# A change to a kernel

A Trainium2 kernel in raw Bass. Each change is traced through the code before it is run; then its result is given, and at the end why.

## The inputs

From the reference program:

~~~python
D_MODEL = 1024
BATCH = 1
SEQ = 512
DEPTH = 1
DEC_BATCH = 8
DEC_SEQ = 8
PAST_LEN = 4096
PAGE_SIZE = 128
HEAD_DIM = 64
N_HEADS_DIFF = 4
DIFF_V_DIM = 2 * HEAD_DIM
N_HEADS_DIL = 8
DIL_PAIRS = ((128, 1), (512, 4), (2048, 16))
WINDOW_MAX = 2048
Q_BLOCK = 128
D_FF = -(-8 * D_MODEL // (3 * 256)) * 256
ROPE_THETA = 10000.0
NORM_EPS = 1e-6
SUBLN_EPS = 1e-5
Q_A_COLS = N_HEADS_DIFF * 2 * HEAD_DIM
V_A_COLS = N_HEADS_DIFF * DIFF_V_DIM
QKV_B_COLS = N_HEADS_DIL * HEAD_DIM
QKV_COLS = 2 * Q_A_COLS + V_A_COLS + 3 * QKV_B_COLS
MIX_WIDTH = V_A_COLS + QKV_B_COLS
SPLIT_POINTS = (Q_A_COLS, 2 * Q_A_COLS, 2 * Q_A_COLS + V_A_COLS,
                2 * Q_A_COLS + V_A_COLS + QKV_B_COLS, 2 * Q_A_COLS + V_A_COLS + 2 * QKV_B_COLS)
SCALE = HEAD_DIM ** -0.5
kernel_name = "hymba_diff_dilated_decode_step"
_drawn_inputs = setup_inputs
def setup_inputs(seed: int = 0) -> dict:
    key = jax.random.key(seed)
    ks = jax.random.split(key, 24)
    f32 = jnp.float32
    n_pages = PAST_LEN // PAGE_SIZE
    n_pool = (5 * DEC_BATCH * n_pages + 3) // 4
    w_buf = min(WINDOW_MAX, PAST_LEN)
    def nrm(k, shape, scale=1.0):
        return scale * jax.random.normal(k, shape, f32)
    page_table = jax.random.permutation(ks[4], n_pool)[:DEC_BATCH * n_pages].reshape(DEC_BATCH, n_pages).astype(jnp.int32)
    return {
        "x_prompt": nrm(ks[0], (BATCH, SEQ, D_MODEL)),
        "x_sample": nrm(ks[1], (DEC_BATCH, DEC_SEQ, D_MODEL)),
        "cache_k_diff": nrm(ks[2], (DEPTH, n_pool, PAGE_SIZE, N_HEADS_DIFF, 2 * HEAD_DIM)),
        "cache_v_diff": nrm(ks[3], (DEPTH, n_pool, PAGE_SIZE, N_HEADS_DIFF, DIFF_V_DIM)),
        "page_table": page_table,
        "state_k_win": nrm(ks[5], (DEPTH, DEC_BATCH, w_buf, N_HEADS_DIL, HEAD_DIM)),
        "state_v_win": nrm(ks[6], (DEPTH, DEC_BATCH, w_buf, N_HEADS_DIL, HEAD_DIM)),
        "norm_attn_g": 1.0 + nrm(ks[7], (DEPTH, D_MODEL), 0.01),
        "w_in": nrm(ks[8], (DEPTH, D_MODEL, QKV_COLS), D_MODEL ** -0.5),
        "lambda_q1": nrm(ks[9], (DEPTH, HEAD_DIM), 0.1),
        "lambda_k1": nrm(ks[10], (DEPTH, HEAD_DIM), 0.1),
        "lambda_q2": nrm(ks[11], (DEPTH, HEAD_DIM), 0.1),
        "lambda_k2": nrm(ks[12], (DEPTH, HEAD_DIM), 0.1),
        "subln_g": 1.0 + nrm(ks[13], (DEPTH, DIFF_V_DIM), 0.01),
        "w_out": nrm(ks[14], (DEPTH, MIX_WIDTH, D_MODEL), MIX_WIDTH ** -0.5),
        "norm_ffn_g": 1.0 + nrm(ks[15], (DEPTH, D_MODEL), 0.01),
        "w_gate": nrm(ks[16], (DEPTH, D_MODEL, D_FF), D_MODEL ** -0.5),
        "w_up": nrm(ks[17], (DEPTH, D_MODEL, D_FF), D_MODEL ** -0.5),
        "w_down": nrm(ks[18], (DEPTH, D_FF, D_MODEL), D_FF ** -0.5),
        "norm_final_g": 1.0 + nrm(ks[19], (D_MODEL,), 0.01),
    }
def setup_inputs(seed=0):
    import zlib
    import numpy as np
    out = dict(_drawn_inputs(seed))
    spreads = {}
    factors = {'norm_attn_g': 5.638,
     'lambda_q1': 6.487,
     'lambda_k1': 8.0,
     'subln_g': 38.311,
     'norm_ffn_g': 32.178,
     'norm_final_g': 31.997,
     'lambda_q2': 8.0,
     'lambda_k2': 8.0}
    for name, (base, spread) in spreads.items():
        noise = np.random.default_rng([zlib.crc32(name.encode()), seed]).standard_normal(out[name].shape)
        drawn = base * np.exp(spread * noise) if base else spread * noise
        out[name] = __import__('jax').numpy.asarray(drawn.astype(out[name].dtype))
    for name, factor in factors.items():
        out[name] = (out[name] * factor).astype(out[name].dtype)
    return out
~~~

## The kernel

This version passes the check below. Parts that the changes do not touch are left out, as marked.

~~~python
import math
import numpy as np
import concourse.bass as bass
from concourse import mybir
F32 = mybir.dt.float32
F32R = mybir.dt.float32r
I32 = mybir.dt.int32
ALU = mybir.AluOpType
ACT = mybir.ActivationFunctionType
AX = mybir.AxisListType
ds = bass.ds
P = 128
D = 1024
KT = D // P
SEQ, DB, DT = 512, 8, 8
# ... lines 16 to 18 left out
NBLK = 5
ROWS = [P, P, P, P, NS]
PAST, PAGE, NPAGES, NPOOL = 4096, 128, 32, 320
WBUF, QKVB = 2048, 512
# ... lines 23 to 46 left out
def constants():
    c = np.zeros((P, C_END), np.float32)
    pos = np.concatenate([np.arange(SEQ), PAST + np.arange(NS) % DT]).astype(np.float32)
# ... lines 50 to 59 left out
    t, second, b = p % DT, p // 16 % 2, p // DT % 4
    for g in range(3):
        n = 4 if g < 2 else 2
        k, e = np.arange(32 * n) // n, np.arange(32 * n) % n
        keys = 16 * (32 * b[:, None] + k) + 4 * g + e if g < 2 else 16 * (96 + k) + 8 + 4 * e + b[:, None]
        c[:, C_LW + P * g:C_LW + P * g + 32 * n] = log_count(WBUF + t[:, None] - keys)
    same = t[:, None] == np.arange(32)[None, :] % DT
    c[:, C_SEL:C_SEL + 32] = same
    c[:, C_SEL + 32:C_SEL + 64] = np.where(same, 0, NEG)
    col = np.arange(MINI_W) - (NS - 2 * DT)
    own = (col[None, :] // DT == second[:, None]) & (col[None, :] >= 0)
    new = t[:, None] - col[None, :] % DT
    c[:, C_MINI:C_MINI + MINI_W] = np.where(own & (new >= 0), 0, NEG)
    c[:, C_MINI + MINI_W:C_MINI + 2 * MINI_W] = np.where(own, log_count(new), NEG)
    c[:, C_FLAGS] = p % 16 >= DT
# ... lines 75 to 77 left out
ITEMS = 2 * DB // 2
QUADS = [8] * 4 + [3] * 4
FIRST = [sum(QUADS[:it]) for it in range(ITEMS)]
KSLOTS = sum(QUADS)
LAG = 8
SLOTS = KSLOTS + LAG + 1
SCOLS = PAST + 2 * NS
WCOLS = WPAGES * P + NS
DENS = 2 * 9 + 4 * 9
def item_of(q):
    it = max(i for i in range(ITEMS) if FIRST[i] <= q)
    return it, q - FIRST[it]
def pages_of(q):
    it, g = item_of(q)
    return 2 if it >= 4 and g == 2 else 4
def is_last(q):
    it, g = item_of(q)
    return g == QUADS[it] - 1
def has_k(t):
    return 0 <= t < KSLOTS
def has_v(t):
# ... lines 99 to 104 stand in the diff
    return 9 * (it % 2) if it < 4 else 18 + 9 * (it - 4)
def half_of(it, g):
    return g // 4 if it < 4 else g // 2
def exps_at(t, i):
    for it in range(ITEMS):
        t0 = FIRST[it] + QUADS[it]
# ... lines 111 to 142 left out
def page_numbers():
    n, out = 0, {}
    for t in range(KSLOTS):
        for i in range(8):
            if i % 4 < pages_of(t):
# ... lines 148 to 151 left out
def x_order():
    out = []
    for t in range(SLOTS):
        for i in range(8):
# ... lines 156 to 159 left out
            if i == 6 and has_v(t - 1) and is_last(t - 1 - LAG):
                out.append(("o", item_of(t - 1 - LAG)[0]))
# ... lines 162 to 165 left out
def z_order():
    out = []
    for t in range(SLOTS):
        for i in range(8):
            if i == 4 and has_k(t) and is_last(t):
                out.append(("n", item_of(t)[0]))
# ... lines 172 to 201 left out
def ring_of(t):
    return 1 if t < KSLOTS else (t - KSLOTS) % 3
def key_load(q, i):
    return i | 1 if q >= FIRST[4] and pages_of(q) == 4 else i
def landings():
    seen, k_lands, v_lands = [[0] * 8 for ring in range(3)], {}, {}
    for q in range(KSLOTS):
        for i in range(8):
            if i % 4 < pages_of(q):
                seen[0][i] += key_load(q, i) == i
# ... lines 212 to 218 stand in the diff
    return k_lands, v_lands
K_LANDS, V_LANDS = landings()
PAIRS = FT // 2
BLOCK_OF = ((1, 0), (2, 3))
def product_no(n, j):
# ... lines 224 to 242 left out
def half_end(t, h):
    return PAGE_NO[t, 4 * h + pages_of(t) - 1] + 1
def build(nc, ins, outs):
    from contextlib import ExitStack
    ctx = ExitStack()
    with ctx:
# ... lines 249 to 253 left out
        def at(name, shape, offset, dt=F32):
            return nc.alloc_sbuf_tensor_at(name, shape, dt, offset=offset)
        ident = at("ident", [P, P], region(512))
# ... lines 257 to 273 left out
        pt_sb = at("pt_sb", [P, 16, 32], region(2048))
# ... lines 275 to 322 left out
        KR = region(16384)
        k_ring = at("k_ring", [P, 8, 512], KR)
        VR = region(16384)
        v_ring = at("v_ring", [P, 2, 4, 512], VR)
# ... lines 327 to 330 left out
        t_ring = at("t_ring", [P, 2, 4, 512], KT0)
        SB = region(4 * SCOLS)
        s_sb = at("s_sb", [P, SCOLS], SB)
# ... lines 334 to 412 left out
        ps = psum("ps", 8)
# ... lines 414 to 416 left out
        S = ps[:, 2, :]
        Z = [ps[:, 3, :], ps[:, 6, :]]
        X, Y, O = ps[:, 4, :], ps[:, 5, :], ps[:, 7, :]
# ... lines 420 to 436 left out
        x_full, x_free, y_full, y_free = sem("x_full"), sem("x_free"), sem("y_full"), sem("y_free")
# ... lines 438 to 441 left out
        k_landed = [sem(f"k_landed{i}") for i in range(8)]
        v_landed = [sem(f"v_landed{i}") for i in range(8)]
        t_landed = [sem(f"t_landed{i}") for i in range(8)]
# ... lines 445 to 451 left out
        pv_half = [sem("pv_half0"), sem("pv_half1")]
# ... lines 453 to 486 left out
        sk = ins["state_k_win"].rearrange("l b (p i) h d -> (l b) p i (h d)", i=16)
        sv = ins["state_v_win"].rearrange("l b (p i) h d -> (l b) p i (h d)", i=16)
        C_OUT, C_DOWN, C_ALL = 24, 32, 32 + 16
        N_CONST = 8
        def norm_bank(u, blk, q):
            if u < NBLK:
                return (tr_ps[:, q], main_ps[:, q], main_ps[:, 2 + q])[blk % 3]
            return (main_ps[:, q], main_ps[:, 2 + q], tr_ps[:, q])[blk % 2 if blk < 4 else 2]
# ... lines 495 to 506 stand in the diff
            return state[b, :, 4 * g + k, :] if pages_of(q) == 4 else state[b, 96:P, 8 + 4 * k:12 + 4 * k, :]
        def raw_count(n, par):
            return n * 8 + (16 - 8 * par)
        def state_pair(state, q, i):
            it, g = item_of(q)
# ... lines 512 to 514 left out
        def _(sp):
# ... lines 516 to 523 left out
            COPIES = 4
            rows = (WBUF - DT) // COPIES
            def shift_window(name, b, q):
                src = ins["state_" + name].rearrange("l b r h d -> (l b) r (h d)")
                dst = outs[name + "_sample"].rearrange("l b r h d -> (l b) r (h d)")
                sp.dma_start(dst[ds(b, 1), q * rows:(q + 1) * rows, :], src[ds(b, 1), DT + q * rows:DT + (q + 1) * rows, :])\
# ... lines 530 to 532 left out
            def load_x(blk):
                src = x_rows[:, blk, :] if blk < 4 else ins["x_sample"].rearrange("b t d -> (b t) d")
                sp.dma_start(x[0:ROWS[blk], blk, :], src).then_inc(x_in[blk], 16)
            for blk in range(NBLK):
                load_x(blk)
                if blk == 0:
                    sp.dma_start(g_rows[:, :], ins["norm_attn_g"].partition_broadcast(P)).then_inc(norm_in[0], 16)
                    sp.dma_start(ident[:, :], consts[:, C_ID:C_ID + P]).then_inc(norm_in[0], 16)
# ... lines 541 to 555 left out
            def c_chunk(n, j, cols, src):
# ... lines 557 to 559 left out
                sp.dma_start(c_raw[:, j, 0:cols * P].rearrange("p (k c) -> p k c", c=P), src).then_inc(w_landed[j], 16)
            ids = {}
            def load_page(keys, q, i):
                it, g = item_of(q)
                h, k = divmod(i, 4)
                n = pages_of(q)
                if it < 4:
                    if k == 0 and g % 2 == 0:
                        first = (2 * it + h) * NPAGES + 4 * g
                        ids[keys, h] = nc.values_load_multi_w_load_instructions(
# ... lines 570 to 577 stand in the diff
                    elif it >= 4:
                        src = state_pair(sk, q, i)
# ... lines 580 to 587 stand in the diff
                        last, h = t - 1, i // 4
                        sp.wait_ge(kt_done, PAGE_NO[last, i] + 1 if i % 4 < pages_of(last) else half_end(last, h))
                    load_page(True, t, i)
            def load_values(t, h):
                if t == KSLOTS:
                    sp.wait_ge(kt_done, half_end(KSLOTS - 1, h))
                elif t == KSLOTS + 1:
                    sp.wait_ge(pv_half[h], t - LAG - 1)
                elif t == KSLOTS + 2:
                    sp.wait_ge(scored if h else half_scored, KSLOTS)
# ... lines 598 to 606 stand in the diff
            def store_k(n):
                T = tile_of(n)
                sp.wait_ge(y_free, Y_NO["t", n] + 1)
                name = "k_diff_prompt" if T < 4 else "k_win_prompt"
                dst = outs[name].rearrange("l o (b p) h d -> p (l o b) (h d)", p=P)
                sp.dma_start(dst[:, :, (T % 4) * P:(T % 4 + 1) * P], k_stage[:, n % 2, :, :]).then_inc(k_stored[n % 2], 16)
            def store_group(g):
                s, keys = g // 2, g % 2 == 0
                sp.wait_ge(y_free, Y_NO["g", g] + 1)
                name, src, done = ("k", ks[:, :], ks_stored) if keys else ("v", v_s[:, s, :], v_stored)
                if s == 0:
                    sp.dma_start(outs[name + "_diff_sample"].rearrange("l b t h d -> (l b t) (h d)"), src).then_inc(done, 16)
                else:
                    dst = outs[name + "_win_sample"].rearrange("l b t h d -> (l b) t (h d)")
                    for b in range(DB):
                        sp.dma_start(dst[b, WBUF - DT:WBUF, :], src[b * DT:(b + 1) * DT, :]).then_inc(done, 16)
                if not keys:
                    dst = outs["v_diff_prompt" if s == 0 else "v_win_prompt"]
                    sp.dma_start(dst.rearrange("l o (b p) h d -> p (l o b) (h d)", p=P),
                                 v_tok[:, :, 512 * s:512 * s + 512]).then_inc(done, 16)
            def load_w_out(half, k):
                sp.dma_start(wo_sb[:, half, k:k + 2, :], w_out[:, k:k + 2, 512 * half:512 * half + 512]).then_inc(wo_in, 16)
# ... lines 629 to 664 left out
            load_values(LAG, 0)
            load_values(LAG, 1)
            for i in range(4):
                load_keys(1, i)
            for t in range(SLOTS):
                for i in range(8):
# ... lines 671 to 676 left out
                    if i == 0 and has_v(t - 1) and t < KSLOTS:
                        load_values(t, 1)
                    if i == 6 and has_v(t) and t + 1 < KSLOTS:
                        load_values(t + 1, 0)
                    if (t, i) == (KSLOTS - 1, 1):
                        load_values(KSLOTS, 0)
                    if (t, i) == (KSLOTS - 1, 4):
                        load_values(KSLOTS + 2, 0)
                        load_values(KSLOTS, 1)
                    if (t, i) == (KSLOTS - 1, 6):
                        load_values(KSLOTS + 1, 0)
                    if (t, i) == (KSLOTS, 0):
                        load_values(KSLOTS + 2, 1)
                        load_values(KSLOTS + 1, 1)
                    if i == 6 and t >= KSLOTS and has_v(t + 3):
                        load_values(t + 3, 0)
                        if not has_v(t + 4):
                            load_pair(1, 1, 0, w_up, True)
                    if (t, i) == (KSLOTS + 1, 1):
                        sp.wait_ge(e_t, KT)
                        load_pair(0, 0, 0, w_gate, True)
            sp.wait_ge(pv_items, ITEMS)
            load_x(4)
            def load_both(i, name, b):
# ... lines 701 to 786 left out
        def _(pe):
            def norm_transposes(u, blk):
# ... lines 789 to 794 left out
                for kt in range(KT):
                    src = xn if u < NBLK else xn2
# ... lines 797 to 817 left out
            def turn_tokens(n):
                T = tile_of(n)
                if kind_of(n) == 1:
                    pe.wait_ge(rope_done, rope_no(n + 1))
                    src = kT[:, T, :]
                else:
                    pe.wait_ge(feat_copied, 2 * n + 2)
                    src = feat[:, n % 2, 0:SEQ]
# ... lines 826 to 830 left out
            def turn_group(g):
                s, keys = g // 2, g % 2 == 0
# ... lines 833 to 837 left out
                for f in range(4):
                    src = (k_s if keys else vT_s)[:, 4 * s + f, :]
# ... lines 840 to 885 left out
            def turn_head(g):
# ... lines 887 to 890 left out
                pe.wait_ge(x_free, X_NO["h", g])
# ... lines 892 to 894 left out
            def main(p):
# ... lines 896 to 920 left out
                else:
                    e = p - ATTN
                    u, half = divmod(e, 2)
# ... lines 924 to 933 left out
            def out_tile(m, kk):
# ... lines 935 to 940 left out
                for k in (2 * kk, 2 * kk + 1):
                    w = slice(k * P, k * P + P)
                    if m == 0:
                        pe.wait_ge(x_free, X_NO["h", k] + 1)
# ... lines 945 to 950 left out
            def turn_back_prompt(m):
# ... lines 952 to 956 left out
                for blk in range(4):
                    last = nc.tensor.transpose(Y[:, blk * P:(blk + 1) * P], y_prompt[:, m % 2, blk * P:(blk + 1) * P],
                                               ident[:, :])
# ... lines 960 to 970 left out
            def score_keys(t, h):
                it, g = item_of(t)
                n = pages_of(t)
# ... lines 974 to 984 left out
                                                kt_sb[:, 4 * h:4 * h + n, c:c + 32], start=r % 2 == 0, stop=r % 2 == 1)
                last.then_inc(scored if h else half_scored, 1)
            def turn_probs(t):
                it, g = item_of(t - LAG)
                n = pages_of(t - LAG)
# ... lines 990 to 998 stand in the diff
                pe.wait_ge(exp_done, EXP_NO[it, 8] + 1)
                pe.wait_ge(x_free, X_NO["m", t])
                nc.tensor.transpose(X[0:NS, 0:P], s_sb[:, mini0(it):mini0(it) + NS], ident[:, :]).then_inc(x_full, 1)
# ... lines 1002 to 1019 stand in the diff
            def weigh_new_values(t):
                it = item_of(t - LAG)[0]
                s = it // 4
                pe.wait_ge(x_free, X_NO["m", t] + 1)
                pe.wait_ge(y_free, Y_NO["g", 2 * s + 1] + 1)
                for h in range(2):
                    for f in range(4):
                        last = nc.tensor.matmul(O[32 * f:32 * f + 32, P * h:P * h + P], ptm[:, 32 * f:32 * f + 32],
                                                v_s[:, s, f * P:(f + 1) * P], start=False, stop=True, skip_group_check=True)
                last.then_inc(pv_items, 1)
            def sample_out(k0):
                for k in range(k0, k0 + 4):
                    for h in range(2):
                        last = nc.tensor.matmul(Z[1][NS * h:NS * h + NS, :], oT_s[:, k, :], wo_sb[:, h, k, :],
# ... lines 1034 to 1039 left out
            def multiply(n, par, j):
# ... lines 1041 to 1049 left out
                elif j == 4:
                    pe.wait_ge(u2_kept, n + 1)
                elif j == 5:
                    pe.wait_ge(p7_kept, n + 1)
                elif j == 6:
# ... lines 1055 to 1061 left out
            def turn_output(it):
                pe.wait_ge(o_scaled, it + 1)
                pe.wait_ge(x_free, X_NO["o", it])
                nc.tensor.transpose(X[:, 0:P], o_row[:, :], ident[:, :]).then_inc(x_full, 1)
# ... lines 1066 to 1072 left out
            for t in range(SLOTS):
                for i in range(8):
                    if i == 4 and has_v(t):
                        turn_probs(t)
                    if i == 4 and has_k(t) and is_last(t):
                        score_new_keys(item_of(t)[0])
                    if i == 6 and has_v(t) and is_last(t - LAG):
# ... lines 1080 to 1120 left out
            def tok_transposes(src, m_done):
                for blk in range(NBLK):
                    r = ROWS[blk]
                    dst = tr_ps[0:r, 0, blk * P:(blk + 1) * P] if blk < 4 else tr_ps[0:r, 1, 0:P]
# ... lines 1125 to 1136 left out
            pe.wait_ge(x_free, len(X_NO))
# ... lines 1138 to 1187 left out
        def _(act):
# ... lines 1189 to 1204 left out
            def split_hi(n):
# ... lines 1206 to 1208 left out
                nc.scalar.activation(w_hi[:, n % 2, :], w_raw[:, n % 3, :], ACT.Copy).then_inc(w_hi_done, 1)
            def copy_tile(n, c):
# ... lines 1211 to 1216 left out
                if c and kind_of(n) == 2:
                    nc.scalar.activation(vT_s[:, tile_of(n), :], M[1][:, SEQ - HALF:HALF], ACT.Copy).then_inc(vs_saved, 1)
                nc.scalar.activation(feat[:, n % 2, c * HALF:(c + 1) * HALF], M[c][:, 0:HALF], ACT.Copy).then_inc(feat_copied, 1)
# ... lines 1220 to 1228 left out
            def evac_tokens(n):
                T = tile_of(n)
                act.wait_ge(y_full, Y_NO["t", n] + 1)
                src = Y.rearrange("p (b c) -> p b c", b=4)
                if kind_of(n) == 1:
                    if T >= 2:
                        act.wait_ge(k_stored[n % 2], 16 * (T // 2))
                    dst = k_stage[:, n % 2, :, :]
                else:
                    dst = v_tok[:, 0:4, T * P:(T + 1) * P]
                nc.scalar.activation(dst, src, ACT.Copy).then_inc(y_free, 1)
            def evac_group(g):
# ... lines 1241 to 1243 left out
                dst = ks[:, :] if g % 2 == 0 else v_s[:, g // 2, :]
                nc.scalar.activation(dst, Y[0:NS, :], ACT.Copy).then_inc(y_free, 1)
# ... lines 1246 to 1253 left out
            def evac_weights(u, c):
# ... lines 1255 to 1258 left out
                nc.scalar.activation(probT[:, u % 2, c, 0:n], Z[c][:, 0:n], ACT.Copy).then_inc(z_free[c], 1)
            def evac_out(T):
                act.wait_ge(pv_done, 4 * T + 4)
                nc.scalar.activation(oT[:, T, :], Y, ACT.Copy).then_inc(y_free, 1)
            def main(p):
# ... lines 1264 to 1281 left out
                elif p >= NORM:
# ... lines 1283 to 1294 left out
                    if r == 12:
                        act.wait_ge(hhi_done, 2 * (NBLK + 3))
                        for kh in range(2):
                            k = slice(4 * kh, 4 * kh + 4)
                            nc.scalar.activation(b1_h[:, k, :], h2[:, k, 0:HALF], ACT.Copy).then_inc(b1_high, 1)
# ... lines 1300 to 1307 left out
                else:
# ... lines 1309 to 1311 left out
                    u, half = divmod(e, 2)
# ... lines 1313 to 1339 left out
            def mix(g):
                act.wait_ge(scores_done, 4 * g + 4)
                act.wait_ge(x_full, X_NO["h", g] + 1)
                nc.scalar.activation(mix_h[:, g, :], X, ACT.Copy, scale=g_sub8 if g < 4 else 1.0).then_inc(mix_hi, 1)
            def out_split_hi(n):
# ... lines 1345 to 1348 left out
                elif n == 25:
                    act.wait_ge(masked, UNITS)
                nc.scalar.activation(o_hi[n % 2][:, :].rearrange("p (k c) -> p k c", c=P),
                                     wo_sb[:, m // 4, :, m % 4 * P:m % 4 * P + P], ACT.Copy).then_inc(w_hi_done, 1)
            def copy_out(m):
# ... lines 1354 to 1356 left out
                nc.scalar.activation(y_prompt[:, m % 2, :], M[m % 2], ACT.Copy).then_inc(e_copied, 1)
            def fetch_q(it):
                if it == 0:
                    act.wait_ge(q_zero, 2)
                else:
                    act.wait_ge(z_full[1], Z_NO["n", it - 1] + 1)
                    act.wait_ge(scored, FIRST[it])
                act.wait_ge(rope_s_done, 4 if it < 4 else rope_no(16))
                t0, col = 4 * (it // 4), 2 * DT * (it % 4)
                src = q_s[:, t0:t0 + 4, col:col + 2 * DT].rearrange("p f (h t) -> p h f t", h=2)
                for b in range(4):
                    for r in range(4 if it else 2):
                        nc.scalar.activation(q_st[32 * b:32 * b + 32, :, :, r, DT * b:DT * b + DT], src[32 * r:32 * r + 32],
                                             ACT.Copy)
                nat = q_nat[:, :, :].rearrange("p f (h c t) -> p h c f t", h=2, c=2)
                for c in range(2):
                    s = slice(64 * c, 64 * c + 64)
                    last = nc.scalar.activation(nat[s, :, c], src[s], ACT.Copy)
                last.then_inc(q_ready, 1)
            def evac_probs(t):
                q = t - LAG
# ... lines 1378 to 1389 stand in the diff
                if it:
                    act.wait_ge(pv_items, it)
                nc.scalar.activation(ptm[:, :], X[0:NS, 0:P], ACT.Copy).then_inc(x_free, 1)
            def exps(it, c):
                act.wait_ge(bias_done, it + 1)
                if 2 <= it < 4:
                    act.wait_ge(den_sum, it - 1)
                half, k = divmod(c, 4)
                if c == 8:
                    part, bias = s_sb[:, mini0(it):mini0(it) + NS], new_bias[:, it:it + 1]
# ... lines 1400 to 1406 stand in the diff
                        part = s_sb[:, at0:at0 + 512 * n].rearrange("p (g m) -> p g m", m=512)[:, :, P * k:P * k + P]
                nc.scalar.activation(part, part, ACT.Exp, scale=SCALE, bias=bias,
                                     accum_out=s_den[:, den0(it) + c:den0(it) + c + 1]).then_inc(exp_done, 1)
            def high_a(n, par):
                act.wait_ge(raw_in[par], raw_count(n, par))
                nc.scalar.activation(a_h[:, :, :], g_raw[:, par, :, 0:P], ACT.Copy).then_inc(form_high, 1)
            def high_s2(n):
                act.wait_ge(form_sum, sum_no(n, "S2"))
                nc.scalar.activation(s2_h[:, :, :], s2_t[:, :, :], ACT.Copy).then_inc(form_high, 1)
            def high_s3(n):
                act.wait_ge(form_sum, sum_no(n, "S3"))
                nc.scalar.activation(s3_h[:, :, :], s3_t[:, :, :], ACT.Copy).then_inc(form_high, 1)
            def high_s1(n):
                act.wait_ge(form_sum, sum_no(n, "S1"))
                nc.scalar.activation(s1_h[:, :, :], s1_t[:, :, :], ACT.Copy).then_inc(form_high, 1)
            def high_a22(n, par):
                act.wait_ge(raw_in[par], raw_count(n, par))
                nc.scalar.activation(a22_h[:, :, :], lhs(par, 1, 1), ACT.Copy).then_inc(form_high, 1)
            def high_s4(n):
                act.wait_ge(form_sum, sum_no(n, "S4"))
                nc.scalar.activation(s4_h[:, :, :], s2_t[:, :, :], ACT.Copy).then_inc(form_high, 1)
            PROMPT, SAMPLES = slice(0, SEQ - HALF), slice(SEQ - HALF, HALF)
            def high_t(t, form, cols):
                act.wait_ge(t_sum, t_sum_no(form, cols is SAMPLES))
                nc.scalar.activation(t[0][:, :, cols], t[2][:, :, cols], ACT.Copy).then_inc(t_high, 1)
            def high_b22(cols):
                act.wait_ge(hhi_done, 4 * NBLK if cols is SAMPLES else 2 * (NBLK + 4))
                nc.scalar.activation(b22[0][:, :, cols], h2[:, 4:8, HALF + cols.start:HALF + cols.stop], ACT.Copy)\
                    .then_inc(t_high, 1)
            def keep(n, par, j, dst, done):
                act.wait_ge(prod_done, product_no(n, j))
                nc.scalar.activation(dst[:, par, :], ps[:, BANKS[par][2 if j == 3 else 0], 0:HALF], ACT.Copy).then_inc(done, 1)
            def c_split_hi(n, j, half, width):
                act.wait_ge(w_landed[j], half * 16 - 240)
                act.wait_ge(w_used, n - 1)
                act.wait_ge(w_lo_done, n - 1)
                nc.scalar.activation(c_hi[j][:, 0:width], c_raw[:, j, 0:width], ACT.Copy).then_inc(w_hi_done, 1)
# ... lines 1444 to 1538 left out
            def high_act(q, j):
                act.wait_ge(prod_done, product_no(2 * PAIRS - 1, j))
                act.wait_ge(a_done, q + 1)
                nc.scalar.activation(a_hi[q][:, :, :], a[:, q, :, :], ACT.Copy).then_inc(ahi_done, 1)
# ... lines 1543 to 1564 left out
            def copy_e(e, j, chunks, first=False):
# ... lines 1566 to 1568 left out
                nc.scalar.activation(y_feat[:, j, :].rearrange("p (c n) -> p c n", c=2), main_ps[:, 2 * j:2 * j + 2, 0:HALF],
                                     ACT.Copy).then_inc(e_copied, 1)
# ... lines 1571 to 1581 left out
            def squares(cols, sums):
                for blk in range(NBLK):
# ... lines 1584 to 1588 left out
                    at0 = 2 * NBLK if sums is ss else 0
                    nc.scalar.activation(y_junk[0:r, cols], x[0:r, blk, cols], ACT.Square,
                                         accum_out=sums[0:r, at0 + blk:at0 + blk + 1]).then_inc(sumsq_done, 1)
# ... lines 1592 to 1602 left out
            for blk in (1, 3):
                nc.scalar.activation(xg_rows(blk), xg_rows(blk), ACT.Copy, scale=rstd[:, blk:blk + 1]).then_inc(y_scaled_act, 1)
        @block.vector
        def _(dve):
# ... lines 1607 to 1616 left out
            def norm_rows(u, blk):
# ... lines 1618 to 1621 left out
                dst, gain = (xn, g_rows) if u < NBLK else (xn2, g_ffn)
# ... lines 1623 to 1647 left out
            def rope(n):
                T = tile_of(n)
                dst, dst_s = (kT, k_s) if kind_of(n) else (qT, q_s)
# ... lines 1651 to 1658 left out
                V.tensor_tensor(dst[:, T, :], feat[:, n % 2, 0:SEQ], rot[:, 0:SEQ], ALU.add).then_inc(rope_done, 1)
# ... lines 1660 to 1699 left out
            def main(p):
# ... lines 1701 to 1724 left out
                elif p >= ATTN:
                    e = p - ATTN
                    u, half = divmod(e, 2)
# ... lines 1728 to 1741 left out
            def mix(g):
                dve.wait_ge(mix_hi, g + 1)
                hi = mix_h[:, g, :].bitcast(F32)
                if g < 4:
                    V.scalar_tensor_tensor(out=mix_l[:, g, :], in0=X, scalar=g_sub8, in1=hi, op0=ALU.mult, op1=ALU.subtract)\
                        .then_inc(x_free, 1)
                else:
                    V.tensor_tensor(mix_l[:, g, :], X, hi, ALU.subtract).then_inc(x_free, 1)
# ... lines 1750 to 1756 left out
            def turn_page(t, i):
                if not has_k(t) or i % 4 >= pages_of(t):
                    return
                at_load = key_load(t, i)
                dve.wait_ge(k_landed[at_load], K_LANDS[t, at_load])
                if t:
                    dve.wait_ge(scored if i >= 4 else half_scored, t)
                V.transpose(kt_sb[:, i, :], k_ring[:, i, :]).then_inc(kt_done, 1)
            def fetch_first_q():
                dve.wait_ge(q_zero, 2)
                dve.wait_ge(rope_s_done, 4)
                src = q_s[:, 0:4, 0:2 * DT].rearrange("p f (h t) -> p h f t", h=2)
                for b in range(4):
                    for r in (2, 3):
                        last = V.tensor_copy(q_st[32 * b:32 * b + 32, :, :, r, DT * b:DT * b + DT], src[32 * r:32 * r + 32])
                last.then_inc(q_ready_dve, 1)
            def keep_new_scores(t):
                it = item_of(t)[0]
                pair, s = it % 4, it // 4
                dve.wait_ge(z_full[1], Z_NO["n", it] + 1)
                if t >= LAG:
                    dve.wait_ge(x_full, X_NO["p", t] + 1)
                c = mini0(it)
                m = s * MINI_W + (NS - 2 * DT) - 2 * DT * pair
                V.tensor_tensor_reduce(out=s_sb[:, c:c + NS], in0=Z[1][:, 0:NS], in1=mini_mask[:, m:m + NS], scale=1.0,
                                       scalar=-3e38, op0=ALU.add, op1=ALU.max, accum_out=turned[:, 32:33]).then_inc(z_free[1], 1)
            def keep_scores(t):
                it, g = item_of(t)
                n = pages_of(t)
                dve.wait_ge(scored, t + 1)
                if t >= LAG:
                    dve.wait_ge(x_full, X_NO["p", t] + 1)
                if it == 4 and g == 0:
# ... lines 1790 to 1796 stand in the diff
                                                  op0=ALU.add, op1=ALU.max, accum_out=g_max[:, k, g:g + 1])
                last.then_inc(s_evac, 1)
            def blocks(a):
                return a.rearrange("p (k t) -> p k t", t=DT)
            def find_bias(it):
                dve.wait_ge(s_evac, FIRST[it] + QUADS[it])
                dve.wait_ge(z_free[1], Z_NO["n", it] + 1)
                V.tensor_reduce(top4, g_max[:, :, 0:QUADS[it]], AX.X, ALU.max).then_inc(top_step, 1)
                dve.wait_ge(top_step, 3 * it + 1)
                V.tensor_tensor(blocks(wide), top4.unsqueeze(2).to_broadcast([P, 4, DT]), blocks(sel_neg), ALU.add)\
# ... lines 1807 to 1810 left out
                V.tensor_reduce(row_max, turned, AX.X, ALU.max).then_inc(row_max_done, 1)
# ... lines 1812 to 1820 left out
                V.tensor_reduce(bias4[it % 2], blocks(spread_t), AX.X, ALU.add).then_inc(bias_done, 1)
            def sum_weights(it):
# ... lines 1823 to 1826 left out
                V.tensor_tensor(blocks(spread), den4.unsqueeze(2).to_broadcast([P, 4, DT]), blocks(sel), ALU.mult)\
# ... lines 1828 to 1831 left out
                V.tensor_reduce(s_sum, spread_t, AX.X, ALU.add).then_inc(den_step, 1)
                dve.wait_ge(den_step, 4 * it + 4)
                V.tensor_tensor(s_sum, s_sum, s_den[:, c0 + 8:c0 + 9], ALU.add).then_inc(den_sum, 1)
            def scale_output(it):
# ... lines 1836 to 1844 left out
                V.tensor_scalar(o_row[:, :], O[:, 0:P], s_fac[:, 0:1], None, ALU.mult).then_inc(o_first, 1)
                dve.wait_ge(o_first, it + 1)
                V.scalar_tensor_tensor(out=o_row[:, :], in0=O[:, P:2 * P], scalar=s_fac[:, 1:2], in1=o_row[:, :],
                                       op0=ALU.mult, op1=ALU.add).then_inc(o_scaled, 1)
            def write_output(it):
                dve.wait_ge(x_full, X_NO["o", it] + 1)
                V.tensor_copy(o_row[:, :], X[:, 0:P]).then_inc(x_free, 1)
                dve.wait_ge(x_free, X_NO["o", it] + 1)
# ... lines 1853 to 1875 left out
            def low(n, form, dst, src, high):
                dve.wait_ge(form_high, form_no(HIGHS, n, form))
                V.tensor_tensor(dst[:, :, :], src, high[:, :, :].bitcast(F32), ALU.subtract).then_inc(form_low, 1)
# ... lines 1879 to 1917 left out
            V.tensor_reduce(lam_sum, lam_prod[:, :, :], AX.X, ALU.add).then_inc(lam_step, 1)
# ... lines 1919 to 1932 left out
            for t in range(SLOTS):
                for i in range(8):
# ... lines 1935 to 1949 left out
                    if (t, i) == (KSLOTS + 7, 1):
                        dve.wait_ge(pv_half[1], KSLOTS - 2)
                        dve.wait_ge(hhi_done, 2 * (NBLK + 4))
                        sum_t3(PROMPT)
                    if (t, i) == (KSLOTS + 7, 3):
                        dve.wait_ge(pv_half[1], KSLOTS - 1)
# ... lines 1956 to 2134 left out
def kernel(**inputs):
# ... lines 2136 to 2142 left out
    for name, a in arrays.items():
        ins[name[3:]] = nc.dram_tensor(name, a.shape, mybir.dt.from_np(a.dtype), kind="ExternalInput").ap()
    for name, shape in _OUTS:
        outs[name] = nc.dram_tensor(f"out_{name}", shape, F32, kind="ExternalOutput").ap()
# ... lines 2147 to 2149 left out
~~~

## The check

Each version is built for the chip and then run in the instruction-level simulator with its race detector on. The run must end, and the outputs must be finite and agree with the reference within bounds. A version can fail by a data race, a semaphore race, a deadlock, NaN or inf, wrong values, a read of memory that it has not written, or a refusal by the build. The simulator fills memory that was never written with NaN and refuses most reads of bytes that still belong to an earlier tile.

## Change 1, to the kernel above

~~~diff
--- before.py
+++ after.py
@@ -99,6 +99,9 @@
     return 0 <= t - LAG < KSLOTS
 def col0(it, g):
     return 512 * g + (0 if it < 4 else WCOLS * ((it - 4) % 3))
+def part0(q, k):
+    it, g = item_of(q)
+    return col0(it, g) + (P * k if pages_of(q) == 4 else 64 * (2 * (k % 2) + k // 2))
 def mini0(it):
     return PAST + NS * (it % 2) if it < 4 else col0(it, 0) + WPAGES * P
 def den0(it):
@@ -212,7 +215,7 @@
                 k_lands[q, i] = 16 * seen[0][i]
     for q in range(KSLOTS):
         for i in range(8):
-            if i % 4 < pages_of(q):
+            if i < 2 or pages_of(q) == 4:
                 here = seen[ring_of(q + LAG)]
                 here[i] += 1
                 v_lands[q, i] = 16 * here[i]
@@ -495,12 +498,20 @@
         block = ctx.enter_context(nc.Block())
         def place_values(queue, q, i, src):
             h, k = divmod(i, 4)
-            n = pages_of(q)
-            if n == 4:
-                src = src.rearrange("(b j) c -> j b c", b=4)
-            rows, ring = slice(k, 32 * n, n), ring_of(q + LAG)
+            rows, ring = slice(k, P, 4), ring_of(q + LAG)
             dst = (k_ring[rows, 4 * h:4 * h + 4, :], v_ring[rows, h, :, :], t_ring[rows, h, :, :])[ring]
-            queue.dma_start(dst, src).then_inc((k_landed, v_landed, t_landed)[ring][i], 16)
+            queue.dma_start(dst, src.rearrange("(b j) c -> j b c", b=4))\
+                .then_inc((k_landed, v_landed, t_landed)[ring][i], 16)
+        def place_state(queue, q, h, x):
+            it, g = item_of(q)
+            b, ring = 2 * (it - 4) + h, ring_of(q + LAG)
+            if pages_of(q) == 4:
+                dst = (k_ring[:, 4 * h + x, :], v_ring[:, h, x, :], t_ring[:, h, x, :])[ring]
+                queue.dma_start(dst, sv[b, 32 * x:32 * x + 32, 4 * g:4 * g + 4, :])\
+                    .then_inc((k_landed, v_landed, t_landed)[ring][4 * h + x], 16)
+            else:
+                src = sv[b:b + 2, 96:P, 8 + 4 * x:12 + 4 * x, :].rearrange("h j b c -> h j (b c)")
+                queue.dma_start(v_ring[x:P:2, 0, :, :].rearrange("p b c -> p (b c)"), src, max_dma_last_dim=None).then_inc(v_landed[x], 16)
         def state_rows(state, q, i):
             it, g = item_of(q)
             b, k = 2 * (it - 4) + i // 4, i % 4
@@ -570,8 +581,8 @@
                             page_ids[0:1, first:first + 8], engines=[sp.engine], min_val=0, max_val=NPOOL - 1,
                             skip_runtime_bounds_check_because="page_table holds numbers of pages in the pool")[1]
                     src = (ck if keys else cv)[ds(ids[keys, h][4 * (g % 2) + k], 1)].squeeze(0)
-                else:
-                    src = state_rows(sk if keys else sv, q, i)
+                elif keys:
+                    src = state_rows(sk, q, i)
                 if keys:
                     if n == 2:
                         src = src.rearrange("p j c -> j p c")
@@ -580,8 +591,10 @@
                     at_first = i - (it >= 4 and n == 4)
                     sp.dma_start(k_ring[:, at_first:i + 1, :].squeeze(1) if at_first == i else k_ring[:, at_first:i + 1, :], src)\
                         .then_inc(k_landed[i], 16)
+                elif it < 4:
+                    place_values(sp, q, i, src)
                 else:
-                    place_values(sp, q, i, src)
+                    place_state(sp, q, h, k)
             def load_keys(t, i):
                 if has_k(t) and i % 4 < pages_of(t) and key_load(t, i) == i:
                     if t:
@@ -598,9 +611,10 @@
                 elif t > KSLOTS + 2:
                     sp.wait_ge(pv_half[h], t - LAG - 2)
                 elif t > LAG:
-                    sp.wait_ge(pv_half[h], t - LAG)
-                for k in range(pages_of(t - LAG)):
-                    load_page(False, t - LAG, 4 * h + k)
+                    sp.wait_ge(pv_half[1 if pages_of(t - LAG - 1) == 2 else h], t - LAG)
+                if h == 0 or pages_of(t - LAG) == 4:
+                    for k in range(pages_of(t - LAG)):
+                        load_page(False, t - LAG, 4 * h + k)
             sp.wait_ge(const_in, 16 * N_CONST)
             for i in range(8):
                 load_keys(0, i)
@@ -990,9 +1004,9 @@
                 pe.wait_ge(exp_done, EXP_NO[it, 4 * half_of(it, g) + 3] + 1)
                 if X_NO["p", t]:
                     pe.wait_ge(x_free, X_NO["p", t])
-                for k in range(4):
-                    c = col0(it, g) + 32 * n * k
-                    last = nc.tensor.transpose(X[0:32 * n, k * P:(k + 1) * P], s_sb[:, c:c + 32 * n], ident[:, :])
+                for k in range(n):
+                    c = col0(it, g) + P * k
+                    last = nc.tensor.transpose(X[:, k * P:(k + 1) * P], s_sb[:, c:c + P], ident[:, :])
                 last.then_inc(x_full, 1)
             def turn_new_probs(t):
                 it = item_of(t - LAG)[0]
@@ -1002,18 +1016,23 @@
             def weigh_values(t, h):
                 q = t - LAG
                 it, g = item_of(q)
-                rows = 32 * pages_of(q)
+                n = pages_of(q)
+                rows, at = (slice(0, P), h) if n == 4 else (slice(64 * h, 64 * h + 64), 0)
                 pe.wait_ge(x_free, X_NO["p", t] + 1)
                 if g == 0 and h == 0 and it:
                     pe.wait_ge(o_scaled, it)
                 ring = ring_of(t)
                 landed = (k_landed, v_landed, t_landed)[ring]
-                for k in range(pages_of(q)):
-                    pe.wait_ge(landed[4 * h + k], V_LANDS[q, 4 * h + k])
+                by_place = it >= 4 and n == 4
+                if not by_place:
+                    for k in range(n):
+                        pe.wait_ge(landed[4 * at + k], V_LANDS[q, 4 * at + k])
                 for b in range(4):
-                    values = (k_ring[0:rows, 4 * h + b, :], v_ring[0:rows, h, b, :], t_ring[0:rows, h, b, :])[ring]
+                    if by_place:
+                        pe.wait_ge(landed[4 * h + b], V_LANDS[q, 4 * h + b])
+                    values = (k_ring[rows, 4 * at + b, :], v_ring[rows, at, b, :], t_ring[rows, at, b, :])[ring]
                     for f in range(4):
-                        last = nc.tensor.matmul(O[32 * f:32 * f + 32, P * h:P * h + P], pt_sb[0:rows, 4 * f + b, :],
+                        last = nc.tensor.matmul(O[32 * f:32 * f + 32, P * h:P * h + P], pt_sb[rows, 4 * f + b, :],
                                                 values[:, f * P:(f + 1) * P],
                                                 start=g == 0 and b == 0 and h == 0, stop=False, skip_group_check=True)
                 last.then_inc(pv_half[h], 1)
@@ -1378,12 +1397,19 @@
                 act.wait_ge(x_full, X_NO["p", t] + 1)
                 if q:
                     act.wait_ge(pv_half[1], q)
-                r = slice(0, 32 * pages_of(q))
-                nc.scalar.activation(pt_sb[r].rearrange("p m (k t) -> p k m t", k=4),
-                                     X[r].rearrange("p (k m t) -> p k m t", k=4, t=DT), ACT.Copy).then_inc(x_free, 1)
+                into = pt_sb[:].rearrange("p m (k t) -> p k m t", k=4)
+                if pages_of(q) == 4:
+                    last = nc.scalar.activation(into, X.rearrange("p (k m t) -> p k m t", k=4, t=DT), ACT.Copy)
+                else:
+                    for h in range(2):
+                        r = slice(64 * h, 64 * h + 64)
+                        last = nc.scalar.activation(into[r, 2 * h:2 * h + 2],
+                                                    X[r, 0:2 * P].rearrange("p (k m t) -> p k m t", k=2, t=DT), ACT.Copy)
+                last.then_inc(x_free, 1)
                 if t > KSLOTS and has_v(t + 2):
-                    for k in range(pages_of(q + 2)):
-                        place_values(act, q + 2, 4 + k, state_rows(sv, q + 2, 4 + k))
+                    if pages_of(q + 2) == 4:
+                        for b in range(4):
+                            place_state(act, q + 2, 1, b)
             def evac_new_probs(t):
                 it = item_of(t - LAG)[0]
                 act.wait_ge(x_full, X_NO["m", t] + 1)
@@ -1400,7 +1426,7 @@
                 else:
                     bias = bias4[it % 2][:, k:k + 1]
                     if it >= 4 and half:
-                        at0 = col0(it, 2) + 64 * k
+                        at0 = part0(FIRST[it] + 2, k)
                         part = s_sb[:, at0:at0 + 64]
                     else:
                         at0, n = col0(it, 4 * half), 4 if it < 4 else 2
@@ -1790,7 +1816,7 @@
                     dve.wait_ge(lw_in, 16)
                 mask = lw[:, P * g:P * g + 32 * n] if it >= 4 else zero.to_broadcast([P, 32 * n])
                 for k in range(4):
-                    c = col0(it, g) + 32 * n * k
+                    c = part0(t, k)
                     last = V.tensor_tensor_reduce(out=s_sb[:, c:c + 32 * n].rearrange("p (j x) -> p j x", x=n),
                                                   in0=S[:, 32 * n * k:32 * n * (k + 1)].rearrange("p (x j) -> p j x", x=n),
                                                   in1=mask.rearrange("p (j x) -> p j x", x=n), scale=1.0, scalar=-3e38,
~~~

### Trace

1. The diff in order:
 - `part0(q, k)` is added. For two-page quads it gives offsets 0, 128, 64, 192 for k = 0..3.
 - `landings` counts V landings for i = 0, 1 only when a quad has two pages.
 - `place_values` always handles four pages. `place_state` is new and writes window values into `k_ring`, `v_ring` or `t_ring`; for two-page quads it writes only `v_ring[x:P:2, 0]`.
 - `load_page` sends window values to `place_state`.
 - `load_values` changes one wait and skips h = 1 of a two-page quad.
 - `turn_probs` makes n transposes of 128 columns into X (bank 4).
 - `weigh_values` uses rows `64h:64h+64` and V half 0 for two-page quads, and waits per block for four-page window quads.
 - `evac_probs` writes `pt_sb` in two parts for two-page quads, and ACT loads only four-page quads.
 - `exps` and `keep_scores` use `part0`.

2. Numbers. `QUADS` gives FIRST = 0, 8, 16, 24, 32, 35, 38, 41, so KSLOTS = 44, LAG = 8 and SLOTS = 53. The two-page quads are q = 34, 37, 40, 43, weighed in slots t = 42, 45, 48, 51. `ring_of` gives 1 for 42, (45-44)%3 = 1, (48-44)%3 = 1 and (51-44)%3 = 1. Does the hard-coded `v_ring` and `v_landed` match the ring read? It does for all four.

3. Score columns. For g = 2 the four 64-column parts are now k=0 at 0, k=2 at 64, k=1 at 128, k=3 at 192. They fill the same 256 columns as before. `exps` reads `part0(FIRST[it] + 2, k)` over 64 columns and `keep_scores` writes `part0(t, k)` over 32n = 64. For four pages `part0` equals P*k, as before. Writer and reader agree.

4. Transposed probabilities. X chunk 0 holds k=0 on partitions 0:64 and k=2 on 64:128; chunk 1 holds k=1 and k=3. `evac_probs` for h=0 takes rows 0:64 into k = 0, 1, and for h=1 rows 64:128 into k = 2, 3. Both orders are right. Are the unwritten parts of `pt_sb`, such as rows 0:64 with k = 2, 3, a problem? Quad 33 wrote all 128 rows, so they are finite. They feed only the output rows of the other sequence, where O used to hold cross products too; `scale_output` takes each half with its own `s_fac` column. The lines that form `s_fac` are left out, but those rows were equally meaningless before.

5. Value layout. For four pages, the key column order "(j x)" puts state row 32b+j, sub-row 4g+x, at partition 4j+x. `place_state` writes `sv[b, 32x:32x+32, 4g:4g+4]` in that order into block x, and `weigh_values` waits `landed[4h+b]` for block b. For two pages, x and (h, j) land at partition 64h+2j+x, with the four blocks b along the free dimension holding the state's rows 8+4x+b. That matches the score order (j x) with x = 2 and the mask formula. Operand starts 0 and 64 are legal row positions. The DMA views have equal counts: 128×512 against 32×4×512, and 64×2048 against 2×32×2048. Whether the builder accepts these differing shapes is not printed.

6. Landing counts. `place_state` increments all of 4h+x for four pages and x = 0, 1 for two pages. `landings` counts `i < 2 or pages_of(q) == 4`, and `weigh_values` waits on `4*at+k` with at = 0, k = 0, 1. Counts agree; h=1 reads the same landed semaphores.

7. Reuse of `v_ring` half 0 after q = 34. The load of q = 35 is `load_values(43, 0)`. Its wait is `pv_half[1 if pages_of(34) == 2 else h], 35`, hence pv_half[1] ≥ 35, which covers both halves' matmuls of q = 34. Does waiting for h=1 at SP's (42, 6) form a cycle? Values of q = 34 are already issued. The key-load placement is in lines left out, so nothing printed closes a cycle.

8. Reuse in the tail. t = 45 (q = 37) uses `pv_half[h], t - LAG - 1`: pv_half[0] ≥ 36, after q = 35, whose h=0 matmul was the only reader of half 0. That closes.

9. t = 48 (q = 40) goes through `elif t > KSLOTS + 2: sp.wait_ge(pv_half[h], t - LAG - 2)`. With h = 0 this is pv_half[0] ≥ 38. The last tenant of `v_ring` half 0 is q = 37. Its h=0 matmuls read partitions 0:64 and make pv_half[0] = 38. Its h=1 matmuls read `v_ring[64:128, 0, b, :]`, since `at` is 0, and signal only pv_half[1] = 38. The new DMA writes `v_ring[x:P:2, 0]`, partitions 64..127 included. Is h=1 covered by another wait?

10. SP issues this load at (45, 6), under `if i == 6 and t >= KSLOTS and has_v(t + 3)`. The printed SP waits before it include pv_half[0] ≥ 37 (from `load_values(47, 0)`), pv_half[1] ≥ 36 at most (from `load_values(45, 1)`), `scored`, `kt_done` and `e_t`. The wait for pv_half[1] ≥ 38 sits in ACT's `evac_probs(46)`, on another queue, and ACT has no loads of its own for q = 40. Could PE run h=1 first? `start=g == 0 and b == 0 and h == 0` makes h=0 the opening half of an item, so h=0 likely runs first here too, and pv_half[0] can reach 38 while h=1 is still to run. Nothing orders the DMA write after the h=1 read.

11. The same happens at t = 51 (q = 43): pv_half[0] ≥ 41, while h=1 of q = 40 still reads half 0. Four-page quads in rings 0 and 2 keep halves apart.

12. Another concern: h=0 uses PE row tile 0 and h=1 row tile 64 into bank 7 at the same quadrants. The Trainium skill's PSUM page says writes from different row tiles into one bank and quadrant can collide. What lies between the two calls is left out, so this stays possible only.

13. Forecast: the arithmetic and counts hold, but the tail's half-0 load of a two-page quad waits only for the h=0 reader, while h=1 reads the same half. An unordered DMA write against a PE read of `v_ring` is expected, a data race. A shape refusal of the new DMA is the lesser alternative.

Verdict before the run: it fails with a data race (chance of passing: 7 in 100).

### Result

The version failed with a data race.

~~~text
PsumBankConflict: PSUM bank conflict (core 0): PE WRITE(ps) and the earlier PE WRITE(ps) both use PSUM bank 7, partitions 0-31, and nothing orders them: the earlier instruction is PE instruction #4495 and engine PE is only synchronized with PE instructions through #4482. PSUM collision: two Tensor Engine matmuls from different row tiles (stationary operands at SBUF partitions 0 and 64, tiling mode 64x32) write the same PSUM bank quadrant (partitions 0-31 and 0-31) without ordering. The PE array runs different row tiles of one tiling mode concurrently; on trn2 this is NRT error 1004 (PSUM_COLLISION) at 4 or more fp32 columns per matmul and silently wrong sums at 1-2 columns.
Prior Instruction I-10227 :  PE Matmult out=[dt.float32@ps_set+3584:[[4096, 32], [1, 128]]] in=[dt.float32@v_ring_112_set+1536:[[4096, 64], [1, 128]], dt.float32@pt_sb_67_set+96:[[512, 64], [1, 32]]] start_tensor_calc=False stop_tensor_calc=False tile_size=(64, 32) tile_position=(0, 0) 
Current Instruction I-10254 :  PE Matmult wait:S[v_landed1]>=560 out=[dt.float32@ps_set+3712:[[4096, 32], [1, 128]]] in=[dt.float32@v_ring_112_set+262144:[[4096, 64], [1, 128]], dt.float32@pt_sb_67_set+32768:[[512, 64], [1, 32]]] start_tensor_calc=False stop_tensor_calc=False tile_size=(64, 32) tile_position=(64, 0) 
~~~

## Trying a fix

Step 12 found it: I-10227 and I-10254 use row tiles 0 and 64 in bank 7; `v_landed1` at 560 is q = 34. The h = 1 matmuls need `pv_half[0]`; `weigh_new_values`, tile 0 again, needs `pv_half[1]`. Steps 9 to 11 need `pv_half[1]` too.

~~~diff
--- before.py
+++ after.py
@@ -610,5 +610,5 @@
                     sp.wait_ge(scored if h else half_scored, KSLOTS)
                 elif t > KSLOTS + 2:
-                    sp.wait_ge(pv_half[h], t - LAG - 2)
+                    sp.wait_ge(pv_half[1 if pages_of(t - LAG - 3) == 2 else h], t - LAG - 2)
                 elif t > LAG:
                     sp.wait_ge(pv_half[1 if pages_of(t - LAG - 1) == 2 else h], t - LAG)
@@ -1024,4 +1024,6 @@
                 ring = ring_of(t)
                 landed = (k_landed, v_landed, t_landed)[ring]
+                if n == 2 and h:
+                    pe.wait_ge(pv_half[0], q + 1)
                 by_place = it >= 4 and n == 4
                 if not by_place:
@@ -1040,4 +1042,6 @@
                 it = item_of(t - LAG)[0]
                 s = it // 4
+                if it >= 4:
+                    pe.wait_ge(pv_half[1], t - LAG + 1)
                 pe.wait_ge(x_free, X_NO["m", t] + 1)
                 pe.wait_ge(y_free, Y_NO["g", 2 * s + 1] + 1)
~~~

Each row-tile change within an item's two-page quad and its new values now waits for completed matmuls, and the loads of q = 40 and 43 wait for both readers. The counts are 35, 38, 41 and 44. The main risk is a deadlock if left-out lines call `weigh_new_values` before the last h = 1 call, though `pv_items` makes that unlikely. The unequal DMA shapes and the values remain unproved. Chance of passing: 77 in 100.

The patched version passed the check.

The pass confirms that the three waits together clear the check and that the guess about left-out lines, `weigh_new_values` after the last h = 1 call, causes no deadlock; the patched version was not run on a chip. It cures the fault by ordering on finished matmuls and keeps the change. It gives up overlap between the halves and the early load of q = 40 and 43. No hunk ran alone, so none is proven separately.

## Why change 1 failed

The deciding rule stands in the message and on the Trainium skill's PSUM page: different row tiles of one tiling mode must not write one bank and quadrant at once, and queue order does not keep them apart. Before the change both halves of a two-page quad read from partition 0, one row tile, so queue order sufficed. The matmuls write 128 columns, and the page measured error 1004 from 4 columns up.

The trace in hindsight. The forecast of a data race came true by another pair of instructions: step 13 ranked the `v_ring` reuse first. Step 12 had the true pair but left it "possible only", since lines between the two calls are left out; the message settles that nothing there orders them.
Steps 9 to 11 describe a second race, in which the load of q = 40 waits for `pv_half[0]` while h = 1 of q = 37 still reads half 0. It follows from the waits that are printed, but lines 671 to 676 of the SP loop are left out and no run reported it; the patched version waits for `pv_half[1]` there. Step 5's doubt about DMA shapes is settled: the patched version was built and passed.

To carry over. When a matmul's contraction rows move to another start partition, compare row tiles with the matmuls before and after it that write the same PSUM bank and quadrant; PE queue order does not order different row tiles of one tiling mode, so look for a wait on the earlier one's completion.
